# A change to a kernel

A Trainium2 kernel in raw Bass. Each change is traced through the code before it is run; then its result is given, and at the end why.

## The inputs

From the reference program:

~~~python
D_MODEL = 1024
BATCH = 1
SEQ = 256
DEPTH = 1
HEAD_DIM = 64
ATTN_GROUPS = ((128, 1), (512, 4), (2048, 16))
N_GROUPS = len(ATTN_GROUPS)
ATTN_HEADS_PER_GROUP = 4
ATTN_GROUP_WIDTH = ATTN_HEADS_PER_GROUP * HEAD_DIM
Q_BLOCK = 128
ROPE_THETA = 10000.0
RWKV_HEADS = 8
RWKV_WIDTH = RWKV_HEADS * HEAD_DIM
DECAY_LORA = 32
ICLR_LORA = 32
GATE_LORA = 96
RWKV_GN_EPS = 64e-5
D_FF = 4 * D_MODEL
PLE_DIM = 256
NORM_EPS = 1e-6
ATTN_QKV_COLS = 3 * N_GROUPS * ATTN_GROUP_WIDTH
RWKV_SPLITS = (RWKV_WIDTH, 2 * RWKV_WIDTH, 3 * RWKV_WIDTH,
               3 * RWKV_WIDTH + DECAY_LORA, 3 * RWKV_WIDTH + DECAY_LORA + ICLR_LORA)
RWKV_COLS = 3 * RWKV_WIDTH + DECAY_LORA + ICLR_LORA + GATE_LORA
GATE_COLS = 2 * D_MODEL
IN_COLS = ATTN_QKV_COLS + RWKV_COLS + GATE_COLS
SB_HEADS = 4
DSA_HEADS = 4
NSA_HEADS = 4
BRANCH_WIDTH = 4 * HEAD_DIM
IDX_HEADS = 4
IDX_DIM = 64
DSA_TOPK = 256
CMP_LEN = 32
CMP_STRIDE = 16
CMP_HIDDEN = 128
SEL_LEN = 64
SEL_TOPN = 16
WINDOW = 512
def setup_inputs(seed=0):
    out = dict(first_inputs(seed))
    for name, value in second_inputs(seed + 1).items():
        if name != "x":
            out[name + "_2"] = value
    return out
def setup_inputs(seed=0):
    import zlib
    import numpy as np
    out = dict(_drawn_inputs(seed))
    spreads = {}
    factors = {'rwkv_k_k': 6.16,
     'rwkv_k_a': 3.393,
     'rwkv_ln_w': 3.925,
     'rwkv_ln_b': 4.059,
     'mix_post_norm': 3.843,
     'ffn_pre_norm': 4.05,
     'ffn_post_norm': 4.598,
     'ple_post_norm': 4.829,
     'norm_mix_2': 3.307,
     'cmp_pos_k_2': 8.0,
     'cmp_w1_k_2': 3.588,
     'cmp_w2_k_2': 3.198,
     'cmp_pos_v_2': 6.583,
     'norm_mem_q_2': 8.0,
     'norm_mem_kv_2': 8.0,
     'norm_ffn_2': 2.813}
    for name, (base, spread) in spreads.items():
        noise = np.random.default_rng([zlib.crc32(name.encode()), seed]).standard_normal(out[name].shape)
        drawn = base * np.exp(spread * noise) if base else spread * noise
        out[name] = __import__('jax').numpy.asarray(drawn.astype(out[name].dtype))
    for name, factor in factors.items():
        out[name] = (out[name] * factor).astype(out[name].dtype)
    return out
~~~

## The kernel

This version passes the check below. Parts that the changes do not touch are left out, as marked.

~~~python
from contextlib import ExitStack
import math
import numpy as np
import concourse.bass as bass
from concourse import mybir
F32 = mybir.dt.float32
F32R = mybir.dt.float32r
ALU = mybir.AluOpType
ACT = mybir.ActivationFunctionType
AX = mybir.AxisListType.X
NEG = -1e30
TAKEN = -3e38
# ... lines 13 to 19 left out
C_ST = C_CA + 256
# ... lines 21 to 120 left out
def program(nc, A, consts, vecs, pt, out):
    with ExitStack() as ctx:
# ... lines 123 to 126 left out
        OR, OC = 0, NR * 2048
# ... lines 128 to 132 left out
        PE, V, S, G = [Engine(sem(n)) for n in ("s_pe", "s_dve", "s_act", "s_pool")]
        SP = Engine(None)
# ... lines 135 to 139 left out
        for n, (off, size) in enumerate(PARTS):
            with ExitStack() as st:
                if off:
                    st.enter_context(nc.sbuf_tensor(f"before{n}", [128, off], F32))
                parts_mem.append(st.enter_context(nc.sbuf_tensor(f"parts{n}", [128, size], F32R)))
        low = ctx.enter_context(nc.sbuf_tensor("low", [128, P], F32))
# ... lines 146 to 162 left out
        def tt(E, o, a, b, op, *toks):
            return E(lambda e: e.tensor_tensor(o, a, b, op), toks)
        def ts(E, o, a, s1, s2, op0, op1, *toks):
            if op1 is None:
                return E(lambda e: e.tensor_scalar(o, a, s1, None, op0), toks)
            return E(lambda e: e.tensor_scalar(o, a, s1, s2, op0, op1), toks)
# ... lines 169 to 174 left out
        def act(o, a, f, *toks, bias=0.0, scale=1.0, accum=None):
            if accum is None:
                return S(lambda e: e.activation(o, a, f, bias=bias, scale=scale), toks)
            return S(lambda e: e.activation(o, a, f, bias=bias, scale=scale, accum_out=accum), toks)
# ... lines 179 to 192 left out
        def dma(E, o, a, sm, *toks):
            E.wait(toks)
            dma_count[sm[0]] = dma_count.get(sm[0], 0) + 16
            E.todo.append(lambda e: e.dma_start(o, a).then_inc(sm[1], 16))
# ... lines 197 to 207 left out
        def vec(name, i, n=1, p=128):
            o = OV + VOFF[name] + i
            return low[0:p, o:o + n]
# ... lines 211 to 218 left out
        def wfree(n, *toks):
            ring.append((n, list(toks)))
# ... lines 221 to 237 left out
        def gemm_f(W, plan, K, evac, rhs, dep, head=0, pool=None, mid=None):
            def load(n):
                wn, slot, wt = wload([wcols(W, c0, w, 0, K, d0, 256) for c0, w, d0 in plan[n][0]])
# ... lines 241 to 266 left out
            for n in range(head, len(plan)):
                wn, w3, wt = load(n)
# ... lines 269 to 288 left out
        class Stream:
# ... lines 290 to 304 left out
            def prepare(self):
# ... lines 306 to 310 left out
                wn, slot, wt = wload(pieces)
                whole = slot[:, 0:nk * width].rearrange("p (k n) -> p k n", k=nk)
                lo = rview(OR + 2048 * wn, nk * width).rearrange("p (k n) -> p k n", k=nk)
                if j < 2:
                    hi, free = self.take()
                    self.used.append(free)
                    self.hi.append(hi)
                hi = self.hi[j % 2][:, 0:nk * width].rearrange("p (k n) -> p k n", k=nk)
                ts_ = []
# ... lines 320 to 334 left out
            def by_features(self, count, evac, pool=None, n0=0, widths=None):
                pool = pool or PG
                for n in range(n0, n0 + count):
                    j = self.at - 1
                    wn, hi, lo, tw = self.next()
                    bank, bt = pool.get()
                    off = 0
                    for q, m in enumerate(widths[n] if widths else [128, 128]):
                        o, c = bank[0:m, 256 * q:256 * q + 256], slice(off, off + m)
                        for k in range(8):
                            mm(o, hi[:, k, c], self.uh[:, k, :], k == 0, False, [x[0] for x in self.tu], tw[k // 4], bt)
                            mm(o, lo[:, k, c], self.uh[:, k, :], False, False)
                            if k == 5:
                                turn_waiting()
                                yield
                        for k in range(8):
                            t = mm(o, hi[:, k, c], self.ul[:, k, :], False, k == 7, [x[1] for x in self.tu], sig=(k == 7))
                        off += 128 if m == 128 else m
                        if q == 0:
                            yield
                    self.done(j, wn, t)
                    pool.put(bank, *evac(bank, n, t))
                    yield
            def by_tokens(self, count, w, evac):
                nk = 8 // count
                banks = [PG.get() for _ in range(2)]
                for s in range(count):
                    j = self.at - 1
                    wn, hi, lo, tw = self.next()
                    for i in range(2):
                        a, (b, bt) = slice(128 * i, 128 * i + 128), banks[i]
                        for kk in range(nk):
                            k = nk * s + kk
                            t = mm3(b[:, 0:w], (self.uh[:, k, a], self.ul[:, k, a]), (hi[:, kk, 0:w], lo[:, kk, 0:w]), k == 0,
                                    k == 7, self.tu, tw[kk // (nk // 2)], bt, sig=(kk == nk - 1))
                            if kk % 2 == 1:
                                turn_waiting()
                                yield
                        if s == count - 1:
                            PG.put(b, *evac(i, b, t))
                    self.done(j, wn, t)
        def gemm_t(slots, lhs, dep, banks, w, K):
            k = 0
            for pieces, nk in slots:
                wn, slot, wt = wload(pieces)
# ... lines 380 to 454 left out
        def turn_waiting():
            while waiting:
                alone(waiting.pop(0))
        def rope(bank, n, tok, dst, cos, sin, zs, t1, prev, done):
# ... lines 459 to 462 left out
            t_r = mm(b2[:, 0:256 * n], const(C_ROT, 128), zs, True, True, t_z, bt, sig=True)
# ... lines 464 to 466 left out
        def drive(main, *turns):
            turns, k, more = list(turns), 0, True
            while more or turns:
                if more:
                    try:
                        next(main)
                    except StopIteration:
                        more = False
                if turns:
                    g = turns[k % len(turns)]
                    try:
                        new = next(g)
                        k += 1
                        if isinstance(new, tuple):
                            turns += new
                    except StopIteration:
                        k %= len(turns)
                        turns = [x for x in turns[k:] + turns[:k] if x is not g]
                        k = 0
        def alone(g):
            while True:
                try:
                    next(g)
                except StopIteration as e:
                    return e.value
# ... lines 492 to 504 left out
        lo, s_lo = view(P + 2048, 1024), sem("s_lo")
        for o, nm_ in ((lo[0:32, 0:512], "rwkv_w2"), (lo[32:64, 0:512], "rwkv_a2"), (lo[0:96, 512:1024], "rwkv_g2")):
            t_lo = dma(S, o, A[nm_][0], s_lo)
        omka = small(4)
        G.wait([t_mh])
        V.wait([t_v])
        t_omka = ts(V, omka, vec("rwkv_k_a", 0, 4), -1.0, 1.0, ALU.mult, ALU.add, t_v)
# ... lines 512 to 525 left out
        n0 = norm_t(0, x_sb, xn, "mix_pre_norm", uT, t_x[0])
# ... lines 527 to 534 left out
        R = P + 11776
        zm = view3(R, 14, 256)
# ... lines 537 to 594 left out
        for _ in range(2):
# ... lines 596 to 600 left out
        G.wait([t_c, t_v])
# ... lines 602 to 604 left out
        E4, CS, CSC, Q4, Qi, Qx, A4, KK, KM = [view(o, 1024) for o in (oE, oCS, oCSC, oQ, oQi, oQx, oA, oKK, oKM)]
# ... lines 606 to 609 left out
        def v42(x):
            return x.rearrange("p (c i t) -> p c i t", c=4, i=2)
        def v8(x):
            return x.rearrange("p (c t) -> p c t", c=8)
        AR = view(oAR, 2048).rearrange("p (c i w t) -> p c i w t", c=4, i=2, w=2)
        VT = view3(oVT, 2, 512)
        BK = view3(oBK, 2, 512)
        zr, zk, zv = zm[:, 0:4, :], zm[:, 4:8, :], zm[:, 8:12, :]
# ... lines 618 to 627 left out
        def rwkv_side():
            t_th = act(zm[0:32, 12, :], zm[0:32, 12, :], ACT.Tanh, t_zm[12])
            t_sg = act(zm[0:96, 13, :], zm[0:96, 13, :], ACT.Sigmoid, t_zm[13])
            onez = view(oVT, 1024)
            t_one = mset(G, onez, 1.0)
            t_one = mset(G, onez.rearrange("p (c t) -> p c t", c=8)[:, :, 0:1], 0.0, t_one)
            yield
            te = []
            def ev_w(bank, b, t):
                for j in range(2):
                    te.append(act(E4[:, 512 * b + 256 * j:512 * b + 256 * j + 256], bank[:, 256 * j:256 * j + 256],
                                  ACT.Sigmoid, t, bias=vec("rwkv_w0", 2 * b + j)))
                return [te[-1]]
            yield from chunk_pairs(lambda o, c, bt, tk, sg: mm(o, lo[0:32, 128 * c:128 * c + 128], zm[0:32, 12, :], True, True,
                                                               bt, tk, sig=sg), ev_w, PB, t_th, t_lo)
            ta = []
            def ev_a(bank, b, t):
                for j in range(2):
                    ta.append(act(A4[:, 512 * b + 256 * j:512 * b + 256 * j + 256], bank[:, 256 * j:256 * j + 256],
                                  ACT.Sigmoid, t, bias=vec("rwkv_a0", 2 * b + j)))
                return [ta[-1]]
            yield from chunk_pairs(lambda o, c, bt, tk, sg: mm(o, lo[32:64, 128 * c:128 * c + 128], zm[32:64, 12, :], True, True,
# ... lines 650 to 654 left out
            yield from chunk_pairs(lambda o, c, bt, tk, sg: mm(o, lo[0:96, 512 + 128 * c:512 + 128 * c + 128], zm[0:96, 13, :],
                                                               True, True, bt, tk, sig=sg), ev_g, PB, t_sg, t_lo)
            t_cs = V(lambda e: e.tensor_tensor_scan(CS, onez, E4, 0.0, ALU.mult, ALU.add), [te, t_one])
            mid = v8(CS)[:, :, 63:64].broadcast_to([128, 8, 128])
            t_cc = tt(V, v8(CSC), v8(CS), mid, ALU.subtract, t_cs)
            fct = small(4)
            t_f = tt(V, fct.unsqueeze(2), v42(CSC)[:, :, 0, 127:128], v42(CS)[:, :, 1, 63:64], ALU.add, t_cc)
            t_qx = tt(G, Qx, CSC, E4, ALU.subtract, t_cc)
            t_q = act(Q4, CSC, ACT.Exp, t_cc, scale=-S0)
            t_qi = act(Qi, CSC, ACT.Exp, t_cc, scale=S0)
            t_qx = act(Qx, Qx, ACT.Exp, t_qx, scale=-S0)
            t_f = act(fct, fct, ACT.Exp, t_f, scale=-S0)
            zks = [t_zm[c] for c in range(12)]
            t_kk = tt(V, v4(KK), zk, bc(vec("rwkv_k_k", 0, 4), 256), ALU.mult, zks)
            t_k2 = tt(V, TMP, KK, KK, ALU.mult, t_kk)
            t_vt = []
            for i in range(2):
                bank, bt = PB.get()
                for c in range(4):
                    t = tr(bank[:, 128 * c:128 * c + 128], zm[:, 8 + c, 128 * i:128 * i + 128], bt, zks, sig=(c == 3))
# ... lines 675 to 681 left out
            def ev_n(bank, b, t):
                c = slice(512 * b, 512 * b + 512)
                t = ts(V, CS[:, c], bank, 1e-24, None, ALU.max, None, t)
                t2 = act(CS[:, c], CS[:, c], ACT.Sqrt, t)
                tn.append(recip(CS[:, c], CS[:, c], t2))
                return [t]
            yield from chunk_pairs(lambda o, c, bt, tk, sg: mm(o, const(C_BLK, 128), TMP[:, 256 * c:256 * c + 256], True, True,
                                                               bt, tk, sig=sg), ev_n, PB, t_k2, t_f)
            t_kn = tt(V, KK, KK, CS, ALU.mult, tn)
            for c in range(4):
                s = slice(256 * c, 256 * c + 256)
                t = ts(V, KM[:, s], A4[:, s], vec("rwkv_k_a", c), omka[:, c:c + 1], ALU.mult, ALU.add, ta, t_omka)
            t_km = tt(V, KM, KM, zk_f, ALU.mult, t)
            yield
            for c in range(4):
                t_ar = stt(AR[:, c, :, 0, :], v42(KK)[:, c], -1.0, v42(Qx)[:, c], ALU.mult, ALU.mult, t_kn, t_qx)
            t_b = tt(G, A4, A4, KK, ALU.mult, t_kn, t)
            t_b = tt(V, A4, A4, Qi, ALU.mult, t_b, t_qi)
            for c in range(4):
                t_r = tt(V, AR[:, c, :, 1, :], zm[:, c, :].rearrange("p (i t) -> p i t", i=2), v42(Q4)[:, c], ALU.mult, t_q)
            for c in range(4):
                t = stt(TMP[:, 256 * c:256 * c + 256], zm[:, c, :], vec("rwkv_r_k", c), KM[:, 256 * c:256 * c + 256],
                        ALU.mult, ALU.mult, t_km, tn)
            t_kt = tt(V, KM, KM, Qi, ALU.mult, t, t_qi)
            for _ in range(4):
                yield
            tb = []
            def ev_b(bank, b, t):
                c = slice(512 * b, 512 * b + 512)
                tb.append(tt(V, BON[:, c], bank, zv_f[:, c], ALU.mult, t))
                return [tb[-1]]
            yield from chunk_pairs(lambda o, c, bt, tk, sg: mm(o, const(C_BLK, 128), TMP[:, 256 * c:256 * c + 256], True, True,
                                                               bt, tk, sig=sg), ev_b, PB, t)
            t_bk = []
            for n, (src, tk) in enumerate(((A4, t_b), (KM, t_kt))):
# ... lines 717 to 724 left out
            t_h0 = mset(G, view(R + 3072, 512), 0.0, t_ar, tg)
# ... lines 726 to 731 left out
            for i in range(2):
                res = {}
                def chain(p):
                    half = slice(64 * p, 64 * p + 64)
                    LN, MN, Xa, Xt, T = [view(o, n) for o, n in zip(chain_off[p], (1024, 1024, 512, 512, 512))]
                    LN4, MN4 = [x.rearrange("p (c w t) -> p c w t", c=4, w=2) for x in (LN, MN)]
                    bt_ = v42(A4)[half, :, i, :]
                    kt_ = v42(KM)[half, :, i, :]
                    a_ = AR[half, :, i, :, :]
                    first = [t_ar, t_r, t_b, t_kt, rw.get("chain_free")]
# ... lines 742 to 758 left out
                    tx = tt(G, quarters(Xa), quarters(Xa), rep(ident, 4), ALU.add, t)
                    t = tt(V, quarters(Xt), LN4[:, :, 0, :], rep(const(C_M0T, 128), 4), ALU.mult, t_dst)
                    txt = tt(G, quarters(Xt), quarters(Xt), rep(ident, 4), ALU.add, t)
                    yield
                    tmm = None
                    for lv in range(6):
# ... lines 765 to 773 left out
                        for c in range(4):
                            s = slice(128 * c, 128 * c + 128)
                            t = mm(bank[:, s], T[:, s], Xt[:, s], True, True, tT, txt, bt, sig=(c == 3))
                        if lv < 5:
                            bank2, bt = PB.get()
                            for c in range(4):
                                s = slice(128 * c, 128 * c + 128)
# ... lines 781 to 856 left out
                for c in range(4):
                    t = act(o_rwkv[:, c, 128 * i:128 * i + 128], bank[:, 128 * c:128 * c + 128], ACT.Identity, tp, tb, t_vt,
                            scale=vec("rwkv_ln_w", c), bias=vec("rwkv_ln_b", c))
# ... lines 860 to 895 left out
        def softmax_e(e, pieces, nm, den, rden, gate, *toks):
# ... lines 897 to 906 left out
            t = ts(V, e, e, rden, None, ALU.mult, None, t)
            return free, t
        def attn_side(par):
# ... lines 910 to 912 left out
            half = slice(64 * par, 64 * par + 64)
            nm, den, rden = small(2), small(1), small(1)
            ma = const(C_MA, 768)
            for i in range(2):
                for hh in range(2):
                    h = 2 * hh + par
                    W = 128 * (i + 1)
# ... lines 920 to 958 left out
        while True:
# ... lines 960 to 967 left out
        mt = view3(P + 4096, 2, 1024)
        tm = [view(P + 8704 + 512 * i, 512) for i in range(4)]
        t_m = {}
        def up(W, K, lhs, dep, evac):
            slots = [wload([wcols(W, 0, 1024, k, 2, 0, 1024)]) for k in range(0, K, 2)]
            for i in range(2):
                for n in range(2):
                    b, bt = PG.get()
                    for k in range(K):
                        wn, slot, wt = slots[k // 2]
                        t = mm(b, lhs[:, k, 128 * i:128 * i + 128], slot[:, 1024 * (k % 2) + 512 * n:1024 * (k % 2) + 512 * n + 512],
                               k == 0, k == K - 1, dep, wt, bt, sig=(k == K - 1))
                    if i == 1 and n == 1:
                        for wn, _, _ in slots:
                            wfree(wn, t)
                    PG.put(b, *evac(i, n, b, t))
                    yield
        def half_of(x, i, n):
            return x[:, i, 512 * n:512 * n + 512]
        def evac_up1(i, n, bank, tok):
            t_m[i, n] = tt(V, half_of(mt, i, n), bank, half_of(gates, i, n), ALU.mult, tok, t_gate)
            return [t_m[i, n]]
        def evac_up2(i, n, bank, tok):
            x = tm[2 * i + n]
            t = tt(V, x, bank, half_of(gates, i, 2 + n), ALU.mult, tok, t_gate)
            t_m[i, n] = tt(G, half_of(mt, i, n), half_of(mt, i, n), x, ALU.add, t, t_m[i, n])
            return [t]
        def gates_up():
            yield from gate_ranges(st1, 4, lambda r, i: gates[:, i, 512 * r:512 * r + 512], t_gate)
            while len(rw.get("attn", [])) < 8:
                yield
            yield from up(A["w_attn_up"][0], 2, o_attn, rw["attn"], evac_up1)
        drive(gates_up(), side, attn_side(0), side, attn_side(1))
        def turned(i, x, hi, lo, t, th, tl):
            a = slice(128 * i, 128 * i + 128)
            for b in range(2):
# ... lines 1004 to 1006 left out
                h = hi[:, 4 * b:4 * b + 4, a]
                th.append(cp(S, h, quarters(bank), tp))
                tl.append(tt(V, lo[:, 4 * b:4 * b + 4, a], quarters(bank), h.bitcast(F32), ALU.subtract, th[-1]))
                PB.put(bank, tl[-1])
                yield
        def full3(W, o, lhs, th, tl):
            slots = [None] * 4
            def prepare(q, *free):
                wn, slot, wt = wload([wcols(W, 512 * (q % 2), 512, 4 * (q // 2), 4, 0, 512)])
                hi, lo, tw = rview(o[q], 2048), rview(OR + 2048 * wn, 2048), []
                for h in range(2):
                    c = slice(1024 * h, 1024 * h + 1024)
                    t = cp(S, hi[:, c], slot[:, c], wt, free)
                    tw.append(tt((V, G)[h], lo[:, c], slot[:, c], hi[:, c].bitcast(F32), ALU.subtract, t))
                slots[q] = (wn, hi, lo, tw)
            def block(i):
                banks = [PG.get(), PA.get()]
                a = slice(128 * i, 128 * i + 128)
                for q in range(4):
                    wn, hi, lo, tw = slots[q]
                    b, bt = banks[q % 2]
                    for kk in range(4):
                        k, c = 4 * (q // 2) + kk, slice(512 * kk, 512 * kk + 512)
                        mm(b, lhs[0][:, k, a], hi[:, c], k == 0, False, th[i], tw[kk // 2], bt)
                        mm(b, lhs[0][:, k, a], lo[:, c], False, False)
                        if kk % 2:
                            yield
                for q, (wn, hi, lo, tw) in enumerate(slots):
                    for kk in range(4):
                        k, c = 4 * (q // 2) + kk, slice(512 * kk, 512 * kk + 512)
                        t = mm(banks[q % 2][0], lhs[1][:, k, a], hi[:, c], False, k == 7, tl[i], sig=(kk == 3))
                    if i == 1:
                        wfree(wn, t)
# ... lines 1040 to 1056 left out
        alone(turned(0, mt, mHi, mLo, [t_m[0, 0], t_m[0, 1]], t_mh[0], t_ml[0]))
        alone(ups)
        H = view3(P + 7168, 2, 1024)
        XN = view3(P + 9216, 2, 1024)
        def full(W, lhs, dep, K):
            slots = [wload([wcols(W, 512 * n, 512, k, min(4, K - k), 0, 512)]) for k in range(0, K, 4) for n in range(2)]
            def block(i):
                banks = [PG.get(), PA.get()]
                for q, (wn, slot, wt) in enumerate(slots):
# ... lines 1066 to 1075 left out
                    if i == 1:
                        wfree(wn, t)
# ... lines 1078 to 1082 left out
        def seam(i, y, t, gain, hsrc, gname, *toks):
            th, r = post_norm(i, y, gain, H, hsrc, XN, t, *toks)
            unbank(y, r)
            if gname is None:
                yield
                return (yield from turn_x(i, H, None, uT, th)), th
            tn = norm_x(i, H, XN, small(1), small(1), th)
            yield
            return (yield from turn_x(i, XN, gname, uT, tn)), th
        def seam_add(i, y, t, gname, *toks):
            r = [tt(V, H[:, i, 512 * n:512 * n + 512], H[:, i, 512 * n:512 * n + 512], y[n], ALU.add, t, toks) for n in range(2)]
# ... lines 1094 to 1096 left out
            return (yield from turn_x(i, XN, gname, uT, tn)), r[1]
        def late(dep, hs, i, g):
            a, b = yield from g
# ... lines 1100 to 1104 left out
        g_mix, g_ffn, g_ple = [gain_load(n, P + o, list(t_m.values()))
                               for n, o in (("mix_post_norm", 0), ("ffn_post_norm", 1024), ("ple_post_norm", 2048))]
        gain = g_mix
        (y0, t), _ = beside(g0, turned(1, mt, mHi, mLo, [t_m[1, 0], t_m[1, 1]], t_mh[1], t_ml[1]), 4)
        (y1, t1), _ = beside(g1, late(t_u, t_h, 0, seam(0, y0, t, gain, xr, "ffn_pre_norm", t_xr)), 9)
        s1 = late(t_u, t_h, 1, seam(1, y1, t1, gain, xr, "ffn_pre_norm", t_xr))
        SX[0] = P + 19968
        hid = view3(P + 11776, 32, 256)
        def split(o, x, n, *toks):
            hi, lo = (rview(SX[0] + o + q * n, n) for q in range(2))
            t = cp(S, hi, x, *toks)
            return hi, lo, tt(V, lo, x, hi.bitcast(F32), ALU.subtract, t)
        class Down:
            def __init__(self, W, lhs, dep, K, o, o_tail):
                self.W, self.lhs, self.dep, self.K, self.o, self.o_tail = W, lhs, dep, K, o, o_tail
                self.at, self.ready = 0, []
            def prepare(self):
                k = self.at
                if k == self.K:
                    return
# ... lines 1125 to 1127 left out
                wn, slot, wt = self.slot
# ... lines 1129 to 1133 left out
                wh, wl = rview(o, 1024), rview(OR + 2048 * wn + 1024 * (k % 2), 1024)
                ah, al = rview(o + 1024, 256), rview(P + 11776 + 256 * k, 256)
                t = cp(S, wh, w, wt, free)
                ts_ = [tt(E, wl[:, c], w[:, c], wh[:, c].bitcast(F32), ALU.subtract, t)
                       for E, c in ((V, slice(0, 640)), (G, slice(640, 1024)))]
                t = cp(S, ah, a, self.dep[k // 2])
                ts_.append(tt(V, al, a, ah.bitcast(F32), ALU.subtract, t))
                self.ready.append((wn, wh, wl, ah, al, ts_))
            def part(self, i, k):
                wn, wh, wl, ah, al, ts_ = self.ready[k]
                a = slice(128 * i, 128 * i + 128)
                for n in range(2):
                    b, bt = self.banks[i][n]
                    c = slice(512 * n, 512 * n + 512)
                    t = mm3(b, (ah[:, a], al[:, a]), (wh[:, c], wl[:, c]), k == 0, k == self.K - 1, ts_, bt, sig=(n == 1))
                if i == 1 and k % 2:
                    wfree(wn, t)
                return t
            def first(self):
                self.banks = [[PG.get(), PA.get()] for _ in range(2)]
                for k in range(self.K):
                    while self.at < min(k + 3, self.K):
                        self.prepare()
                    t = self.part(0, k)
                    if k < self.K - 8:
                        self.used[k % 3] = self.part(1, k)
# ... lines 1160 to 1166 left out
        class Ranges:
# ... lines 1168 to 1170 left out
            def start(self, step):
# ... lines 1172 to 1176 left out
                for i in range(2):
                    hi, lo = (x[:, :, 128 * i:128 * i + 128] for x in self.u)
                    x = uT[:, :, 128 * i:128 * i + 128]
                    t = cp(S, hi, x, self.dep[i])
                    self.tu.append(tt(V, lo, x, hi.bitcast(F32), ALU.subtract, t))
                    self.prepare()
            def prepare(self):
# ... lines 1184 to 1189 left out
                wn, slot, wt = self.slot
                hi, lo, t = split(4096 + 2048 * (j % 3), slot[:, 1024 * (j % 2):1024 * (j % 2) + 1024], 1024, wt, self.used[j % 3])
                if j % 2:
                    wfree(wn, t)
                self.pieces.append((hi, lo, t))
            def run(self):
                for r in range(len(self.cols)):
                    banks = [P4.get() for _ in range(2)]
                    for c in range(4):
                        j = 4 * r + c
                        self.prepare()
                        hi, lo, tw = self.pieces[j]
                        for i in range(2):
                            a = slice(128 * i, 128 * i + 128)
                            for kk in range(2):
                                k, w = 2 * c + kk, slice(512 * kk, 512 * kk + 512)
                                t = mm3(banks[i][0], (self.u[0][:, k, a], self.u[1][:, k, a]), (hi[:, w], lo[:, w]), k == 0,
                                        k == 7, self.tu, tw, banks[i][1], sig=(kk == 1))
                            if c == 3:
                                P4.put(banks[i][0], *self.evac(r, i, banks[i][0], t))
# ... lines 1210 to 1223 left out
        def ff_in(W, head, ranges, tail, n0, evac, dn, *free):
            yield from gemm_f(W, head, 8, evac, uT, t_u, head=4, pool=P4, mid=ranges.start)
            yield from ranges.run()
            yield from gemm_f(W, tail[:1], 8, lambda b, n, t: evac(b, n0 + n, t), uT, t_u, pool=P4)
# ... lines 1228 to 1232 left out
            yield from gemm_f(W, tail[1:], 8, lambda b, n, t: evac(b, n0 + 1 + n, t), uT, t_u, pool=P4)
# ... lines 1234 to 1244 left out
        def evac_relu2_t(r, i, bank, tok):
            st, free = stage[r % 2][i], st_free[r % 2][i]
            t = act(st, bank, ACT.Relu, tok, free)
            t = tt(V, st, bank, st, ALU.mult, t)
            waiting.append(to_hid(st, 8 + 4 * r, i, t, free))
# ... lines 1250 to 1259 left out
        def seam_h(i, y, t):
# ... lines 1261 to 1263 left out
            yield from turned(i, H, gh, gl, th, t_gh[i], t_gl[i])
# ... lines 1265 to 1268 left out
        (y1, t1), _ = beside(dn.second(), seam_h(0, y0, t), 2)
# ... lines 1270 to 1272 left out
        (z0, t), _ = beside(g0, s1, 8)
# ... lines 1274 to 1276 left out
        def ple_seam(i, z, t):
            te = []
            for n in range(2):
                c = slice(512 * n, 512 * n + 512)
                ta = act(XN[:, i, c], z[n], ACT.Sigmoid, t, t_gh, t_h)
                te.append(tt(V, pE[:, i, c], pE[:, i, c], XN[:, i, c], ALU.mult, ta, t_pe))
            unbank(z, ta)
            th, _ = post_norm(i, [pE[:, i, 0:512], pE[:, i, 512:1024]], gain, H, H, XN, te, ta)
            tn = norm_x(i, H, XN, small(1), small(1), th)
            yield
            return (yield from turn_x(i, XN, "norm_mix_2", uT, tn)), th
        (z1, t1), _ = beside(g1, late(t_u, t_h2, 0, ple_seam(0, z0, t)), 7)
# ... lines 1289 to 1300 left out
        t_vt2 = []
        def evac_a(bank, n, tok):
# ... lines 1303 to 1318 left out
        plan2 = [([(0, 256, 0)], [128, 128]), ([(256, 256, 0)], [128, 128]), ([(768, 256, 0)], [128, 128]),
                 ([(1152, 256, 0)], [128, 128]), ([(1476, 256, 0)], [128, 128]),
                 (dup(1024, 0) + dup(1408, 128), [128, 128]), (dup(1860, 0) + dup(1988, 128), [128, 128]),
                 ([(1732, 128, 0)], [128])]
        VP = [(512, 256, 0), (1088, 64, 256), (1924, 64, 320), (2052, 76, 384), (1472, 4, 460)]
        st2 = Stream(fslots(w2in, plan2[4:]) + [([wcols(w2in, c0, w, k, 4, d0, 464) for c0, w, d0 in VP], 4, 464, 464) for k in (0, 4)]
                     + tslots(w2in, 2128, 6))
        def main_a():
            yield from gemm_f(w2in, plan2[:4], 8, evac_a, uT, t_u, head=4, pool=P4, mid=stream_start(st2, t_u))
            yield from st2.by_features(4, evac_a, pool=P4, n0=4, widths=[w for _, w in plan2])
        beside(main_a(), s1, 5)
        wsc, g12 = small(8), small(24)
        def evac_vt2(i, b, t):
            fr = [cp(S, vt[:, i, 0:256], b[:, 0:256], t)]
            fr.append(act(g12[:, 12 * i:12 * i + 12], b[:, 448:460], ACT.Sigmoid, t))
            for d in range(2):
                fr.append(cp(V, vt[:, i, 256:640].rearrange("p (n d v) -> p n d v", n=3, d=2)[:, :, d, :],
                             b[:, 256:448].rearrange("p (n v) -> p n v", n=3), t, fr[1]))
            fr.append(ts(V, wsc[:, 4 * i:4 * i + 4], b[:, 460:464], 0.0625, None, ALU.mult, None, t))
            t_vt2.extend(fr)
            return fr
        alone(st2.by_tokens(2, 464, evac_vt2))
        t_oc = {0: [], 1: [], 2: []}
        def stick():
            Z = view(P + 26152, 1536)
            SPL = view(P + 27688, 1536)
            TM = view(P + 29224, 1536)
            z4 = Z.rearrange("p (h t) -> p h t", h=4)
            s4 = SPL.rearrange("p (h t) -> p h t", h=4)
            st = const(C_ST, 384)
            tz = []
            for par in range(2):
                half = slice(64 * par, 64 * par + 64)
# ... lines 1352 to 1359 left out
                ta = stt(zz[:, :, 0:256], halves(b0), 0.125, rep(st[:, 0:256], 2), ALU.mult, ALU.add, t)
                tb_ = stt(zz[:, :, 256:384], b1[:, 0:256].rearrange("p (h t) -> p h t", h=2), 0.125, rep(st[:, 256:384], 2),
                          ALU.mult, ALU.add, t)
                PA.put(b0, ta)
                PA.put(b1, tb_)
                tz += [ta, tb_]
                yield
            t = act(TM, Z, ACT.Abs, tz)
            t = act(TM, TM, ACT.Exp, t, scale=-1.0)
            t = act(TM, TM, ACT.Ln, t, bias=1.0)
            t_sp = stt(SPL, Z, 0.0, TM, ALU.max, ALU.add, t)
# ... lines 1371 to 1373 left out
            for hp in range(2):
                hs = slice(2 * hp, 2 * hp + 2)
# ... lines 1376 to 1380 left out
                ta = tt(V, z4[:, hs, 0:256], z4[:, hs, 0:256], halves(b0), ALU.subtract, t)
                PA.put(b0, ta)
                b1, bt1 = PA.get()
                for q in range(2):
                    t = mm(b1[:, 128 * q:128 * q + 128], LI, s4[:, 2 * hp + q, 256:384], True, True, bt1, sig=True)
                tb_ = tt(V, z4[:, hs, 256:384], z4[:, hs, 256:384], b1[:, 0:256].rearrange("p (h t) -> p h t", h=2), ALU.subtract, t)
                PA.put(b1, tb_)
                tw += [ta, tb_]
                yield
            tw = act(Z, Z, ACT.Exp, tw)
            yield
            for par in range(2):
                half = slice(64 * par, 64 * par + 64)
                b0, bt0 = PA.get()
                for hh in range(2):
                    h = 2 * hh + par
                    o = 256 * hh
                    mm(b0[half, o:o + 256], vt[:, 0, 64 * h:64 * h + 64], z4[:, h, 0:256], True, False, tw, t_vt2, bt0)
                    t = mm(b0[half, o + 128:o + 256], vt[:, 1, 64 * h:64 * h + 64], z4[:, h, 256:384], False, True, sig=True)
# ... lines 1400 to 1403 left out
        def scores4(i, qc, kc, W, pool, *toks):
            banks = [pool.get() for _ in range(2)]
            ts_ = []
            for par in range(2):
                half = slice(64 * par, 64 * par + 64)
# ... lines 1409 to 1412 left out
                ts_.append(t)
            return banks, ts_
        def turn4(E, eT, W, te, pool, et_free, toks=None):
            out_ = []
            for j in range(W // 128):
                bank, bt = pool.get()
                for h in range(4):
                    t = tr(bank[:, 128 * h:128 * h + 128], E[:, h, 128 * j:128 * j + 128], te, bt, sig=(h == 3))
# ... lines 1421 to 1424 left out
        def spread(bank, br, i, t, pool):
            fr = []
            for par in range(2):
                half = slice(64 * par, 64 * par + 64)
# ... lines 1429 to 1432 left out
        def dsa(i):
            W = 128 * (i + 1)
            o_rel, o_acc, o_e, o_et = ((P + 11264, P + 30760, P + 25128, P + 25640),
                                       (P + 1536, P + 2560, P + 3392, P + 4416))[i]
            rel, E, eT = view3(o_rel, 4, W), view3(o_e, 4, W), view(o_et, 4 * W)
            acc, add, m8 = view(o_acc, W), view(o_acc + W, W), small(8)
# ... lines 1439 to 1450 left out
            for h in range(4):
                ta = stt(acc[:, 0:W], rel[:, h, 0:W], wsc[:, 4 * i + h:4 * i + h + 1], src, ALU.mult, ALU.add,
                         tr_, t_vt2, None if h == 0 else ta)
# ... lines 1454 to 1456 left out
            for r in range(8):
                a, w = acc[:, 0:W], cur[:, 0:W]
                t = V(lambda e, w=w: e.max(m8, w), [ta])
                ta = V(lambda e, a=a, w=w: e.match_replace(a, m8, w, TAKEN), [t])
                if r % 2:
                    yield
            t = ts(V, add[:, 0:W], acc[:, 0:W], TAKEN, NEG, ALU.is_gt, ALU.mult, ta)
            ta = tt(V, add[:, 0:W], add[:, 0:W], msk, ALU.add, t)
            banks, t = scores4(i, 0, 6, W, PA, ks)
            te = []
            for h in range(4):
                b = banks[h % 2][0]
                hh = h // 2
                free, t_ = softmax_e(E[:, h, 0:W], [(b[:, 256 * hh:256 * hh + W], add[:, 0:W], E[:, h, 0:W])],
                                     nm[:, h:h + 1], den[:, h:h + 1], rden[:, h:h + 1], None, t, ta)
# ... lines 1472 to 1475 left out
            _, tT = turn4(E, eT, W, te, PA, None)
# ... lines 1477 to 1483 left out
        def nsa_keys():
# ... lines 1485 to 1511 left out
            for q, (b, t_) in enumerate(((bk, t_k), (bv, t))):
# ... lines 1513 to 1518 left out
                t2 = act(y, y, ACT.Sigmoid, t2, scale=2.0 * math.sqrt(2.0 / math.pi))
# ... lines 1520 to 1527 left out
            wn, slot, wt = wload([(lambda s, o=o: s[:, o:o + 64], A[nm_][0])
# ... lines 1529 to 1532 left out
            wfree(wn, t2)
# ... lines 1534 to 1539 left out
        def nsa(i, kc, vc, t_kc, t_vc):
            W = 128 * (i + 1)
            o_e, o_et, o_ec, o_etc = ((P + 23080, P + 23592, P + 24616, P + 24104),
                                      (P + 9216, P + 10240, P + 6468, P + 6528))[i]
            E, eT = view3(o_e, 4, W), view(o_et, 4 * W)
# ... lines 1545 to 1553 left out
            for par, (b, bt) in enumerate(((sb_, sbt), (sb2, sbt2))):
                half = slice(64 * par, 64 * par + 64)
# ... lines 1556 to 1559 left out
                tc_ = stt(EC[:, par::2, :], b3_, 0.125, rep(const(C_CMA + 15 * i, 15), 2), ALU.mult, ALU.add, t, ec_free)
                PA.put(b, tc_)
            t = red(mx, EC, ALU.max, tc_)
            t = tt(V, EC, EC, bc(mx, 15), ALU.subtract, t)
            t = act(EC, EC, ACT.Exp, t)
            t = tt(V, EC, EC, rep(const(C_CMM + 15 * i, 15), 4), ALU.mult, t)
            t = red(mx, EC, ALU.add, t)
            t = ts(V, mx, mx, 1e-30, None, ALU.max, None, t)
            t = recip(mx, mx, t)
            gi = g12[:, 12 * i:12 * i + 12].rearrange("p (h b) -> p h b", b=3)
            t = tt(V, mx, mx, gi[:, :, 0], ALU.mult, t, t_vt2)
# ... lines 1571 to 1580 left out
            for br in (1, 2):
                banks, t = scores4(i, 4, 7 + br, W, PA, t_rc[4], t_rc[7 + br])
                te = []
                for h in range(4):
                    b = banks[h % 2][0]
                    hh = h // 2
                    free, t_ = softmax_e(E[:, h, 0:W], [(b[:, 256 * hh:256 * hh + W], msk, E[:, h, 0:W])],
                                         nm[:, h:h + 1], den[:, h:h + 1], rden[:, h:h + 1], gi[:, h, br:br + 1],
                                         t, t_vt2, e_free)
# ... lines 1590 to 1593 left out
                e_free, tT = turn4(E, eT, W, te, PA, et_free)
                yield
                for j in range(i + 1):
                    lastmm = br == 2 and j == i
                    t = mm(o_bank, vt[:, j, 256 + 128 * br:384 + 128 * br], eT[:, 512 * j:512 * j + 512], False, lastmm,
                           tT, sig=(j == i))
                et_free = t
                yield
            spread(o_bank, 2, i, t, PB)
        t_g2 = []
        gate_main2 = gate_ranges(st2, 6, lambda r, i: half_of(gate2[r // 2], i, r % 2), t_g2)
        drive(gate_main2, nsa_keys(), dsa(1), dsa(0), stick())
        mt = view3(P + 17920, 2, 1024)
        tm = [view(P + 24064 + 512 * i, 512) for i in range(2)]
        t_m = {}
        tmr = [None] * 2
        def evac_up(br):
            def f(i, n, bank, tok):
                m, g = half_of(mt, i, n), half_of(gate2[br], i, n)
                if br == 0:
                    t_m[i, n] = t = tt(V, m, bank, g, ALU.mult, tok, t_g2)
                    return [t]
                t = tt(V, tm[n], bank, g, ALU.mult, tok, tmr[n])
                t_m[i, n] = tmr[n] = tt(G, m, m, tm[n], ALU.add, t, t_m[i, n])
                return [t]
            return f
        all_oc = [t_oc[0], t_oc[1], t_oc[2]]
        mHi, mLo = parts(P + 1536, P + 3584)
        t_mh, t_ml = [[], []], [[], []]
        ups = [up(A["w_up_2"][0, br], 2, oC[:, 2 * br:2 * br + 2, :], t_oc[br], evac_up(br)) for br in range(3)]
        for _ in range(3):
            next(ups[0])
        g0, g1, prepare = full3(A["w_out_2"][0], [P + 26152, P + 28200, P + 19968, P + 11776], (mHi, mLo), t_mh, t_ml)
        prepare(0, all_oc)
        alone(ups[0])
        gate0_free = list(t_m.values())
        next(ups[1])
        prepare(1, all_oc)
        for _ in range(2):
            next(ups[1])
        prepare(2, all_oc)
        alone(ups[1])
        gate1_free = list(t_m.values())
        next(ups[2])
        prepare(3, gate0_free)
        for _ in range(2):
            next(ups[2])
        alone(turned(0, mt, mHi, mLo, [t_m[0, 0], t_m[0, 1]], t_mh[0], t_ml[0]))
        alone(ups[2])
# ... lines 1643 to 1648 left out
        def mem_norm():
            for i in range(2):
                t_mT[i] += yield from norm_t(i, mem_sb, mem_n, "norm_mem_kv_2", memT, t_mem, t_oc[0], t_oc[1], t_oc[2])
        def fill():
            yield from turned(1, mt, mHi, mLo, [t_m[1, 0], t_m[1, 1]], t_mh[1], t_ml[1])
            yield from mem_norm()
        (y0, t), _ = beside(g0, fill(), 3)
        t_u, t_h = [[], []], [[], []]
        (y1, t1), _ = beside(g1, late(t_u, t_h, 0, seam_add(0, y0, t, "norm_mem_q_2", t_h2)), 9)
# ... lines 1658 to 1663 left out
        def mem_kv():
            yield from gemm_f(w_kv, [([(0, 256, 0)], [128, 128])], 8, evac_mk, memT, t_mT)
        def mem_v():
            banks = [PG.get() for _ in range(2)]
            t = yield from gemm_t([([wcols(w_kv, 256, 256, 0, 8, 0, 256)], 8)], memT, t_mT, banks, 256, 8)
# ... lines 1669 to 1678 left out
        alone(gemm_f(A["w_mem_q_2"][0], [([(0, 256, 0)], [128, 128])], 8, evac_mq, uT, t_u))
        t_om = []
        def mem_side(i):
            o = P + 11776 + 2048 * i
            E, eT = view3(o, 4, 256), view(o + 1024, 1024)
# ... lines 1684 to 1688 left out
            for par in range(2):
                half = slice(64 * par, 64 * par + 64)
# ... lines 1691 to 1694 left out
                for hh in range(2):
                    h = 2 * hh + par
                    free, t_ = softmax_e(E[:, h, :], [(b[:, 256 * hh:256 * hh + 256], zero, E[:, h, :])], nm[:, h:h + 1],
# ... lines 1698 to 1701 left out
            _, tT = turn4(E, eT, 256, te, pool, None)
# ... lines 1703 to 1724 left out
        (y1, t1), _ = beside(g1, late(t_u, t_h2, 0, seam_add(0, y0, t, "norm_ffn_2", t_h)), 99)
# ... lines 1726 to 1743 left out
        def evac_swiglu_t(r, i, bank, tok):
            q = r // 2
            st, free = stage2[q % 2][i], st_free2[q % 2][i]
# ... lines 1747 to 1751 left out
            waiting.append(to_hid(st, 4 + 4 * q, i, t, free))
# ... lines 1753 to 1815 left out
~~~

## The check

Each version is built for the chip and then run in the instruction-level simulator with its race detector on. The run must end, and the outputs must be finite and agree with the reference within bounds. A version can fail by a data race, a semaphore race, a deadlock, NaN or inf, wrong values, a read of memory that it has not written, or a refusal by the build. The simulator fills memory that was never written with NaN and refuses most reads of bytes that still belong to an earlier tile.

## Change 1, to the kernel above

~~~diff
--- before.py
+++ after.py
@@ -1147,7 +1147,7 @@
                     c = slice(512 * n, 512 * n + 512)
                     t = mm3(b, (ah[:, a], al[:, a]), (wh[:, c], wl[:, c]), k == 0, k == self.K - 1, ts_, bt, sig=(n == 1))
                 if i == 1 and k % 2:
-                    wfree(wn, t)
+                    wfree(wn, ts_)
                 return t
             def first(self):
                 self.banks = [[PG.get(), PA.get()] for _ in range(2)]
~~~

### Trace

1. The diff has one hunk, in `Down.part`. `wfree(wn, t)` becomes `wfree(wn, ts_)`. It touches the tokens stored beside ring slot `wn` (2048 columns from `OR + 2048 * wn`). No bank, shape, semaphore count or address changes.

2. Form of the argument. `wfree(n, *toks)` runs `ring.append((n, list(toks)))`, so the entry becomes `(wn, [ts_])`, a list inside a list. Other calls pass nested lists as tokens: `[te, t_one]` into `V`, and `self.dep[k // 2]`-style lists into `cp`. `prepare(0, all_oc)` passes a list of lists through `free`. Nesting is therefore accepted, and no Python error follows.

3. What `ts_` stands for. `prepare` builds it from two subtractions writing `wl[:, c]`, V on columns 0:640 and G on 640:1024, plus V's subtraction writing `al`. The cast `t = cp(S, wh, w, wt, free)` precedes them. When `ts_` is met, the raw weights `w` in the slot have been read and the low parts are written.

4. Where `wl` lives: `rview(OR + 2048 * wn + 1024 * (k % 2), 1024)`. That is inside the ring slot itself, in place over the raw weights. `wh` is at `o`, outside the slot. So the slot has a later reader, `mm3(b, (ah[:, a], al[:, a]), (wh[:, c], wl[:, c]), ...)`, whose weight pair includes `wl`. The old `t` was the signalled last matmul (`sig=(n == 1)`) of row block 1, after all such reads.

5. Hand run of `first`, k=0: `prepare` has run for 0, 1 and 2 before `part(0, 0)`. Pieces 0 and 1 share slot s0, and piece 2 starts slot s1. `part(0, 0)` and `part(1, 0)` follow. At k=1, piece 3 is prepared, then `part(0, 1)` and `part(1, 1)` run, and i=1 with odd k returns s0 with tokens `ts_` of piece 1. The matmuls of `part(0, 1)` and `part(1, 1)` wait for those same `ts_`. They come after the tokens, so the tokens cannot imply them.

6. Does another wait on the reload cover those matmuls? The body of `wload` is left out; the entry it takes carries the waits stored by `wfree`. The wait list for s0 now names only V and G ticks. Those ticks carry history: the cast waits `free`, and `self.used[k % 3] = self.part(1, k)` suggests that is the matmul of piece k-3. For a middle trip, k=11, `ts_` implies at most the matmuls of piece 8. Pieces 9, 10 and 11 are not implied, and pieces 10 and 11 both have `wl` in the slot being returned.

7. Could intervening loads on the queue of SP supply the order? With a first-in, first-out ring of NR slots, the loads issued between the return and the reuse wait for entries appended earlier. Those entries hold split tokens of earlier pieces, which are older still. Later casts do wait for these matmuls, but the reload is not shown waiting for those casts. That the DMA is issued later in program text orders nothing, because the engines run separate streams; the Trainium skill's architecture overview says they synchronise only through semaphores.

8. Is the ring reused while this matters? Each slot holds two pieces, and the number of pieces, K, covers the hidden features (32 chunks in `hid`), so about 16 loads pass through the ring in that down product. NR is not printed, but later code (`up`, `full`, `full3`) also loads through the same ring. Slots are therefore reused repeatedly, both within `first` and afterwards.

9. The last trips: for k >= K - 8, block 1 is run from `second`, through the same `part`, so those slots also return with tokens met long before their matmuls. The earlier trips already expose the hazard.

10. Timing: preparation runs up to three pieces ahead, so `ts_` may be met while TensorE is still on an earlier piece. A DMA write of new weights over `wl` can then land before or during the matmul reads. Values might also go wrong, yet the unordered write against read is the prior fault. No wait cycle can arise, because the new tokens are met earlier than the old one.

11. Weighing: the reload of a ring slot is ordered after the writes of `wl` but not after the matmuls that read it. No printed line closes the gap. A race detector should report the DMA write against the TensorE read in SBUF before any output comparison. Wrong values rank second. The forecast is a data race.

Verdict before the run: it fails with a data race (chance of passing: 3 in 100).

### Result

The version failed with a data race.

~~~text
RaceCondition: Single-core race (core 0)
WRITE(low) without proper synchronization with prior op READ(parts0) which is PE instruction #2084, but this WRITE is only synchronized with PE instructions through #2082. The current op is SDMA packets on HWDGE queue of SP (qSPDynamicHW) engines 0,1,2,3,4,5,6,7,8,9,10,11,12,13,14,15 (#59 on engine 0).
Prior Instruction I-4281 :  PE Matmult out=[dt.float32@psum_set+512:[[4096, 128], [1, 512]]] in=[dt.float32r@parts0_set:[[2048, 128], [1, 512]], dt.float32r@parts8_set+1024:[[3840, 128], [1, 128]]] start_tensor_calc=False stop_tensor_calc=False tile_size=(128, 128) tile_position=(0, 0) 
Current Instruction I-163 :  SP DMACopy wait:S[s_dve]>=258 out=[dt.float32@low_set:[[21440, 128], [1024, 2], [1, 1024]]] in=[dt.float32@in_w_ff_out_dram_set+1572864:[[1024, 128], [131072, 2], [1, 1024]]] queue=qSPDynamicHW mode=Copy oob_is_err=True cce_op=AluOpType.bypass single_packet=False ant_dge_precooked=True  update:S[s_w0]+=16
~~~

## Why change 1 failed

Another version passed the same check. Against the failing version (the hunks that bear on the fault; 9 others are left out):

~~~diff
--- before.py
+++ after.py
@@ -1147,7 +1150,7 @@
                     c = slice(512 * n, 512 * n + 512)
                     t = mm3(b, (ah[:, a], al[:, a]), (wh[:, c], wl[:, c]), k == 0, k == self.K - 1, ts_, bt, sig=(n == 1))
                 if i == 1 and k % 2:
-                    wfree(wn, ts_)
+                    wfree(wn, t)
                 return t
             def first(self):
                 self.banks = [[PG.get(), PA.get()] for _ in range(2)]
~~~

`wfree(wn, ts_)` hands a ring slot back with the tokens of the V and G subtractions that fill `wl` and `al`. `wl` is `rview(OR + 2048 * wn + 1024 * (k % 2), 1024)`, so it lies inside that slot. The `mm3` calls read it after `ts_`, and when `ts_` is met the odd piece's reads are still to come and those of the even piece may be.

In the message, SP instruction I-163 loads `in_w_ff_out` from element 1572864. That is row 1536, so with 128 rows a piece it is pieces 12 and 13. It shows a wait on `s_dve` >= 258, and the checker finds it ordered after PE only through #2082. Matmul #2084 (I-4281) reads 512 columns at offset 0 of `parts0`, which fits the `wl` of an even piece with n = 0. Its other operand, `parts8` + 1024, fits `ah` for i = 0. The row of 3840 is 3 times 1280, which fits three areas used in turn, so the piece number is likely a multiple of 6. Piece 0 fits best: piece 6 in the slot that pieces 12 and 13 reload would suggest a ring of three slots, and the load of pieces 6 and 7 over pieces 0 and 1 should then have been reported first. The printed lines do not settle this.

The rule comes from the message and the code: a write must be ordered after the earlier read. The repair `wfree(wn, t)` names the signalled last matmul, and the tensor engine page says matmuls complete in program order, so the order is cured, not hidden.

A chip would be exposed too: the architecture overview says engines synchronise only through semaphores. Actual corruption is not run.

The trace in hindsight. The forecast was right. Steps 4 to 7 decided it: `wl` sits in the returned slot, its readers wait for `ts_`, and the reload inherits only subtraction tokens. Step 6 rested on the left-out body of `wload` and on the unseen use of `self.used`; step 7 on the unseen ring order; step 8 on the unprinted NR and K; step 9 on the left-out `second`. The result settles the doubt in steps 6 and 7: the load's printed wait is on `s_dve`, and PE order reaches only #2082 while #2084 reads the slot. It also confirms reuse inside this product, since the load is for pieces 12 and 13. The wrong values named as second are not run.

To carry over. When the token that frees a buffer changes, list every reader of those bytes, including in-place derived data such as `wl`, and check that the new token is signalled after the last of them and not before it.
